# A change to a kernel

A Trainium2 kernel in raw Bass. Each change is traced through the code before it is run; then its result is given, and at the end why.

## The inputs

From the reference program:

~~~python
D_MODEL = 1024
BATCH = 1
SEQ = 512
DEPTH = 1
A_HEADS = 8
A_HEAD_DIM = 128
A_WIDTH = A_HEADS * A_HEAD_DIM
IDX_HEADS = 8
IDX_DIM = 64
TOPK_MAX = 256
Q_BLOCK = 64
B_HEADS = 8
B_KEY_DIM = 128
B_VAL_DIM = 128
B_QK_WIDTH = B_HEADS * B_KEY_DIM
B_V_WIDTH = B_HEADS * B_VAL_DIM
CONV_WIDTH = 4
CHUNK = 64
ROPE_THETA = 500000.0
ROPE_FRACTION = 4
EPS = 1e-6
SPLIT_SIZES = (A_WIDTH, A_WIDTH, A_WIDTH, A_WIDTH,
               IDX_HEADS * IDX_DIM, IDX_DIM, IDX_HEADS,
               B_QK_WIDTH, B_QK_WIDTH, B_V_WIDTH, B_V_WIDTH, B_HEADS, B_HEADS,
               D_MODEL, D_MODEL)
D_IN = 4 * A_WIDTH + IDX_HEADS * IDX_DIM + IDX_DIM + IDX_HEADS + 2 * B_QK_WIDTH + 2 * B_V_WIDTH + 2 * B_HEADS + 2 * D_MODEL
kernel_name = "hybrid_dsa_gdn_gated_merge_block"
_drawn_inputs = setup_inputs
def setup_inputs(seed: int = 0) -> dict:
    key = jax.random.key(seed)
    ks = jax.random.split(key, 20)
    nrm = jax.random.normal
    d = D_MODEL
    conv_ch = 2 * B_QK_WIDTH + B_V_WIDTH
    dt = jnp.exp(jax.random.uniform(ks[10], (DEPTH, B_HEADS), minval=np.log(1e-3), maxval=np.log(1e-1)))
    return {
        "x": nrm(ks[0], (BATCH, SEQ, d), jnp.float32),
        "c": nrm(ks[1], (BATCH, d), jnp.float32),
        "positions": (jnp.arange(SEQ, dtype=jnp.int32)[None, :]
                      + jax.random.randint(ks[2], (BATCH, 1), 0, 1024, dtype=jnp.int32)),
        "w_ada": nrm(ks[3], (DEPTH, d, 3 * d), jnp.float32) * (0.5 * d ** -0.5),
        "b_ada": nrm(ks[4], (DEPTH, 3 * d), jnp.float32) * 0.01,
        "pre_norm_gain": 1.0 + 0.05 * nrm(ks[5], (DEPTH, d), jnp.float32),
        "post_norm_gain": 1.0 + 0.05 * nrm(ks[6], (DEPTH, d), jnp.float32),
        "w_in": nrm(ks[7], (DEPTH, d, D_IN), jnp.float32) * d ** -0.5,
        "idx_k_ln_gain": 1.0 + 0.05 * nrm(ks[8], (DEPTH, IDX_DIM), jnp.float32),
        "idx_k_ln_bias": 0.02 * nrm(ks[9], (DEPTH, IDX_DIM), jnp.float32),
        "dn_conv_w": nrm(ks[11], (DEPTH, CONV_WIDTH, conv_ch), jnp.float32) * CONV_WIDTH ** -0.5,
        "dn_a_log": jnp.log(jax.random.uniform(ks[12], (DEPTH, B_HEADS), minval=1.0, maxval=16.0)),
        "dn_dt_bias": dt + jnp.log(-jnp.expm1(-dt)),
        "dn_norm_gain": 1.0 + 0.05 * nrm(ks[13], (DEPTH, B_VAL_DIM), jnp.float32),
        "w_a_out": nrm(ks[14], (DEPTH, A_WIDTH, d), jnp.float32) * A_WIDTH ** -0.5,
        "w_b_out": nrm(ks[15], (DEPTH, B_V_WIDTH, d), jnp.float32) * B_V_WIDTH ** -0.5,
        "w_o": nrm(ks[16], (DEPTH, d, d), jnp.float32) * d ** -0.5,
    }
def setup_inputs(seed=0):
    import zlib
    import numpy as np
    out = dict(_drawn_inputs(seed))
    spreads = {}
    factors = {'b_ada': 3.62, 'idx_k_ln_gain': 4.176, 'idx_k_ln_bias': 6.978, 'dn_norm_gain': 2.752}
    for name, (base, spread) in spreads.items():
        noise = np.random.default_rng([zlib.crc32(name.encode()), seed]).standard_normal(out[name].shape)
        drawn = base * np.exp(spread * noise) if base else spread * noise
        out[name] = __import__('jax').numpy.asarray(drawn.astype(out[name].dtype))
    for name, factor in factors.items():
        out[name] = (out[name] * factor).astype(out[name].dtype)
    return out
~~~

## The kernel

This version passes the check below. Parts that the changes do not touch are left out, as marked.

~~~python
from contextlib import ExitStack
import numpy as np
import concourse.bass as bass
from concourse import mybir
ALU = mybir.AluOpType
ACT = mybir.ActivationFunctionType
AX_X = mybir.AxisListType.X
F32 = mybir.dt.float32
F32R = mybir.dt.float32r
BF16 = mybir.dt.bfloat16
I32 = mybir.dt.int32
P = 128
D = 1024
S = 512
KT = D // P
NT = S // P
HEADS = 8
HD = 128
IDX_HEADS, IDX_DIM = 8, 64
TOPK = min(256, S // 4)
CONV = 4
THETA = 500000.0
EPS = 1e-6
AW = HEADS * HD
COL_AQ, COL_AK, COL_AV, COL_AZ = 0, AW, 2 * AW, 3 * AW
COL_IQ = 4 * AW
COL_IK = COL_IQ + IDX_HEADS * IDX_DIM
COL_BQ = COL_IK + IDX_DIM + IDX_HEADS
COL_BK, COL_BV, COL_BZ = COL_BQ + AW, COL_BQ + 2 * AW, COL_BQ + 3 * AW
COL_BETA = COL_BQ + 4 * AW
COL_GA = COL_BETA + 2 * HEADS
COL_GB = COL_GA + D
D_IN = COL_GB + D
N_SMALL = IDX_DIM + IDX_HEADS + 2 * HEADS
SM_IW, SM_BETA, SM_DECAY = IDX_DIM, IDX_DIM + IDX_HEADS, IDX_DIM + IDX_HEADS + HEADS
FILL = -1.0e38
TAKEN = -3.0e38
MASKED = -1.0e30
(C_ID, C_TRIU, C_TRIL, C_FILL, C_ONES, C_M16, C_M32, C_MLOW, C_MUP) = range(9)
N_CST = 9
SUB = 16
R_CONV, R_GAIN, R_BADA, R_C = 0, CONV * 24, CONV * 24 + 8, CONV * 24 + 24
R2_LNG, R2_LNB, R2_NG = 0, 1, 2
RING = 4
PROJ_BANKS = 3
OUT_COLS = [0, 128, 384, 256, 512, 640, 896, 768]
UNITS = ([("S", 0), ("K", 0)] + [("K", h) for h in range(1, 6)] + [("I", n) for n in range(4)]
# ... lines 48 to 55 left out
Q_OUT = len(UNITS)
UNITS += [("O", n) for n in range(8)]
N_ROUNDS = 4 * (Q_OUT - 2)
def begins(kind, h):
    return 4 * (UNITS.index((kind, h)) - 2)
def ends_at(kind, h):
    return max(0, begins(kind, h) + 4)
R_DELTA = [begins("Q", h) for h in range(HEADS)]
R_KEY = [ends_at("K", h) for h in range(HEADS)]
R_LOW = [10, 11, 13, 14, 17, 18, 46, 50]
R_GRAM = [13, 15, 17, 19, 22, 26, 74, 90]
R_INV = [25, 97]
R_ROPE = [max(ends_at("AK", h), ends_at("AQ", h)) + 3 for h in range(HEADS)]
R_ATT = [192] + [188 + 16 * h for h in range(1, HEADS)]
R_MIX = [begins("GB", m) for m in range(KT)]
R_MASK = R_DELTA[7] + 14
SO = [0, 128, 384, 768]
PO = [0, 512, 896, 1152]
# ... lines 74 to 88 left out
        half = rot // 2
# ... lines 90 to 96 left out
    def __init__(self, sem, steps):
        self.sem, self.steps, self.made = sem, list(steps), 0
        assert len(set(self.steps)) == len(self.steps)
    def at(self, step, h=0):
        return self.sem, h * len(self.steps) + (self.steps.index(step) + 1)
    def inc(self, step):
        assert self.steps[self.made % len(self.steps)] == step, (step, self.steps[self.made % len(self.steps)])
        self.made += 1
        return self.sem, 1
def build(nc, x, c, positions, w_ada, b_ada, pre_gain, post_gain, w_in, ln_gain, ln_bias, conv_w, a_log, dt_bias,
          norm_gain, w_a_out, w_b_out, w_o, cst_in, cols_in, out):
    with ExitStack() as ctx:
        program(nc, ctx, x, c, positions, w_ada, b_ada, pre_gain, post_gain, w_in, ln_gain, ln_bias, conv_w, a_log,
                dt_bias, norm_gain, w_a_out, w_b_out, w_o, cst_in, cols_in, out)
def program(nc, ctx, x, c, positions, w_ada, b_ada, pre_gain, post_gain, w_in, ln_gain, ln_bias, conv_w, a_log,
            dt_bias, norm_gain, w_a_out, w_b_out, w_o, cst_in, cols_in, out):
    cursor = [-(-nc.sbuf_base // 64) * 64]
    def place(name, shape, dt=F32, at=None):
        size = int(np.prod(shape[1:])) * (2 if dt == BF16 else 4)
        size = -(-size // 64) * 64
        if at is None:
            at = cursor[0]
            cursor[0] += size
        assert at + size <= nc.sbuf_usable_end, (name, at + size, nc.sbuf_usable_end)
        where[name] = at
        return nc.alloc_sbuf_tensor_at(name, list(shape), dt, offset=at)
    where = {}
    ROW = S * 4
# ... lines 125 to 127 left out
    small_cols = place("small_cols", [P, 64])
# ... lines 129 to 131 left out
    nhalf = place("nhalf", [P, 8])
# ... lines 133 to 145 left out
    L = place("L", [P, HEADS, NT, P])
# ... lines 147 to 151 left out
    U = place("U", [P, 2, NT, P])
    T = place("T", [P, NT, P])
# ... lines 154 to 203 left out
    gate = place("gate", [P, D], at=where["binv"])
    ada = [place("ada0", [P, D], at=where["diag"]), place("ada1", [P, D], at=where["tz"] + ROW)]
    x_res = place("x_res", [P, NT, D], at=where["h_hi"])
    out_sb = place("out_sb", [P, NT, D], at=where["h_lo"])
    oscr = place("oscr", [P, NT, 2, S], at=where["kraw"])
# ... lines 209 to 216 left out
    prow = place("prow", [P, P], at=where["w_hi"] + 2 * S * 4)
    prow2 = place("prow2", [3, P], at=where["w_hi"] + 2 * S * 4 + P * 4)
    gc_dram = nc.dram_tensor("gc_rows", (HEADS, S), F32).ap()
    STEP = SUB * P + SUB
    TILE = P // SUB * STEP
    l_dram = nc.dram_tensor("lower_tiles", (HEADS * NT * TILE,), F32).ap()
    inv_dram = nc.dram_tensor("inverse_tiles", (2, 4 * NT * TILE), F32).ap()
    ps = ctx.enter_context(nc.psum_tensor("ps", [P, 8, S], F32))
    def bank(b):
        return ps[:, b, :]
    def tiles(ap):
        return ap.rearrange("p (i f) -> p i f", i=NT)
    ident, triu, ones = cst[:, C_ID, :], cst[:, C_TRIU, :], cst[:, C_ONES, :]
    def over_tiles(block):
        return cst[:, block:block + 1, :].to_broadcast([P, NT, P])
    G, GC, GL, BETA, EGC, EKD, EGL, NBEGC, HBETA, TMP, NBETA = range(11)
    SS, RK, RK2, LCOL, VCOL, KCOL, SSQ, RQ = range(8)
    def gh(slot, h, n=P):
        v = gsc[:, slot, :, h:h + 1]
        return v.to_broadcast([P, NT, n]) if n > 1 else v
    def gcol(slot, h, i):
        return gsc[:, slot, i, h:h + 1]
    def gvec(slot, h):
        return gsc[:, slot, :, h]
    def kcol(slot, h, i):
        return kst[:, slot, h, i:i + 1]
    def per_tile(ap, n=P):
        return ap.unsqueeze(2).to_broadcast([P, NT, n])
    def pcol_at(n, h):
        return pcol[:, 0, n + h:n + h + 1]
    def blk(i):
        return slice(i * P, (i + 1) * P)
    def upper(i):
        return slice(i * P + 64, (i + 1) * P)
    def keys(qt):
        return slice(SO[qt], SO[qt] + (qt + 1) * P)
    def sem(name):
        return ctx.enter_context(nc.semaphore(name))
    def steps(name, names):
        return Steps(sem(name), names)
    s_rows, s_cst, s_pos, s_x, s_sc, s_bc, s_xres, s_out = (sem(n) for n in (
        "rows_loaded", "constants_loaded", "positions_loaded", "x_loaded", "scalars_loaded", "gate_rows_loaded",
        "residual_loaded", "output_stored"))
# ... lines 260 to 287 left out
    LOGITS = [(hd, qt) for hd in range(IDX_HEADS) for qt in (1, 2, 3)]
# ... lines 289 to 318 left out
    a_mask = steps("a_mask", ["m1", "m2", "m3"])
    aq_act, ak_act, av_act, az_act = (steps(n, ["c"]) for n in ("aq_act", "ak_act", "av_act", "az_act"))
    az_dve = steps("az_dve", ["s"])
    rope_dve = steps("rope_dve", ["sh", "ss", "ad"])
    rope_pool = steps("rope_pool", ["cc"])
    attend_pe = steps("attend_pe", ["Vt", "s0", "s1", "s2", "s3", "pt0", "pt1", "pt2", "pt3", "pv"])
    attend_act = steps("attend_act", ["Vt", "e0", "e1", "e2", "e3", "pc0", "pc1", "pc2", "pc3", "hi"])
    attend_dve = steps("attend_dve", ["m0", "m1", "m2", "m3", "nb", "rc", "p0", "p1", "p2", "p3", "oa", "lo"])
    mix_act = steps("mix_act", ["tb", "yhi"])
    mix_dve = steps("mix_dve", ["yb", "ya", "ys", "ylo"])
    gate_dve = steps("gate_dve", [f"g{k}" for k in range(KT)] + ["gate0", "gate1", "gp"])
    gate_pe = steps("gate_pe", ["gate"])
    norm_pe = steps("norm_pe", [f"t{t}" for t in range(NT)])
    norm_act = steps("norm_act", [f"sq{t}" for t in range(NT)])
    norm_pool = steps("norm_pool", [f"{a}{t}" for t in range(NT) for a in ("ms", "rs")])
    norm_dve = steps("norm_dve", [f"{a}{t}" for t in range(NT) for a in ("n", "x")])
    def taken(q):
        kind, n = UNITS[q]
        return {"S": (small_act, "smT"), "K": (key_dve, "3"), "I": (iq_act, "q"), "GA": (ga_act, "t"), "Q": (q_dve, "3"),
                "V": (v_dve, "3"), "Z": (z_dve, "s"), "AQ": (aq_act, "c"), "AK": (ak_act, "c"), "AV": (av_act, "c"),
                "AZ": (az_dve, "s"), "GB": (mix_act, "tb"), "BO": (mix_dve, "yb"), "AO": (mix_dve, "ya")}[kind], n
    def take_wait(eng, q):
        (made, step), n = taken(q)
        eng.wait_ge(*made.at(step, n))
    def unit_bank(kind, h):
        return UNITS.index((kind, h)) % PROJ_BANKS
    def unit_ready(eng, kind, h):
        eng.wait_ge(unit_done, UNITS.index((kind, h)) + 1)
    block = ctx.enter_context(nc.Block())
    @block.sync
    def _(sp):
# ... lines 350 to 361 left out
        sp.dma_start(pos_i[:], positions.to_broadcast([P, S])).then_inc(s_pos, 16)
        sp.dma_start(small_cols[:, 48:56], a_log.rearrange("(a n) -> a n", a=1).to_broadcast([P, 8])).then_inc(s_sc, 16)
        sp.dma_start(small_cols[:, 56:64], dt_bias.rearrange("(a n) -> a n", a=1).to_broadcast([P, 8])).then_inc(s_sc, 16)
        for k in range(KT):
            sp.dma_start(w_ada_sb[:, k, :], w_ada[k * P:(k + 1) * P, 0:2 * D]).then_inc(s_ada[k], 16)
        def columns(w, col):
            return w.rearrange("(k p) n -> p k n", p=P)[:, :, col:col + P]
# ... lines 369 to 372 left out
        FIRST = {"K": COL_BK, "Q": COL_BQ, "V": COL_BV, "Z": COL_BZ, "I": COL_IQ, "GA": COL_GA, "GB": COL_GB, "AQ": COL_AQ,
                 "AK": COL_AK, "AV": COL_AV, "AZ": COL_AZ}
        def load(q):
            kind, n = UNITS[q]
            if kind in FIRST:
                src = columns(w_in, FIRST[kind] + n * P)
            elif kind == "O":
                src = columns(w_o, OUT_COLS[n])
            else:
                src = columns(w_b_out if kind == "BO" else w_a_out, n * P)
            if q >= RING:
                sp.wait_ge(lo_made, q - RING + 1)
            sp.dma_start(raw[:, q % RING, :, :], src).then_inc(s_raw[q % RING], 16)
        def clear():
            sp.wait_ge(*pro_pool.at("zero"))
            for n in range(2):
                sp.dma_start(inv_dram[n].rearrange("(p f) -> p f", p=P), zero[:]).then_inc(s_zero, 16)
        def key_decay(h):
            sp.dma_start(L[:, h].rearrange("p i f -> p (i f)"), gc_dram[h:h + 1, :].to_broadcast([P, S])).then_inc(s_low[h], 16)
        def query_decay(h):
            if h >= 1:
                sp.wait_ge(*q_pool.at("qe", h - 1))
            sp.dma_start(P_b[:], gc_dram[h:h + 1, :].to_broadcast([P, S])).then_inc(s_pb, 16)
        def whole_tiles(ap, h):
            return bass.AP(ap.tensor, ap.offset + h * NT * TILE, [[P, P], [TILE, NT], [1, P]])
        def store_lower(h):
            sp.wait_ge(*gram_dve.at("L", h))
            sp.dma_start(whole_tiles(l_dram, h), L[:, h]).then_inc(s_lst[h], 16)
        def sub_blocks(ap, h, count):
            return bass.AP(ap.tensor, ap.offset + h * NT * TILE, [[STEP, count], [P, SUB], [1, SUB]])
        def lower_blocks(h):
            sp.wait_ge(s_lst[h], 16)
            if h == 4:
                sp.wait_ge(*inv_dve.at(f"r{SUB - 1}", 0))
            sp.dma_start(binv[32 * (h % 4):32 * (h % 4) + 32, 0], sub_blocks(l_dram, h, 32)).then_inc(s_blk[h // 4], 16)
        def store_inverse(b):
            sp.wait_ge(*inv_dve.at("U", b))
            if b == 0:
                sp.wait_ge(s_zero, 2 * 16)
            else:
                sp.wait_ge(s_T, 4 * 16)
                for par in range(2):
                    sp.wait_ge(s_U[par], 2 * 16)
            for n in range(2):
                sp.dma_start(sub_blocks(inv_dram[n], 0, P), binv[:, 1 + n]).then_inc(s_inv[b], 16)
        def load_inverse(h):
            sp.wait_ge(s_inv[h // 4], 2 * 16)
            if h >= 2:
                sp.wait_ge(*scan_pe.at("V3", h - 2))
            sp.dma_start(U[:, h % 2], whole_tiles(inv_dram[1], h % 4)).then_inc(s_U[h % 2], 16)
            if h >= 1:
                sp.wait_ge(*solve_pe.at("dU64", h - 1))
            sp.dma_start(T[:], whole_tiles(inv_dram[0], h % 4)).then_inc(s_T, 16)
        def gate_weights(k):
            if k == 0:
                sp.wait_ge(*attend_pe.at("pv", HEADS - 1))
                sp.wait_ge(*attend_dve.at("lo", HEADS - 1))
            if k >= 2:
                sp.wait_ge(*gate_dve.at(f"g{k - 2}"))
            sp.dma_start(ada[k % 2][:], w_ada[k * P:(k + 1) * P, 2 * D:3 * D]).then_inc(s_gada[k % 2], 16)
        def gate_rows():
            sp.wait_ge(*gate_dve.at(f"g{KT - 1}"))
            sp.dma_start(ada[0][:], b_ada[2 * D:3 * D].rearrange("(a n) -> a n", a=1).to_broadcast([P, D])).then_inc(s_bc, 16)
            sp.dma_start(ada[1][:], post_gain.rearrange("(a n) -> a n", a=1).to_broadcast([P, D])).then_inc(s_bc, 16)
        for q in range(1, RING):
            load(q)
        for r in range(-13, N_ROUNDS + 8):
# ... lines 440 to 458 left out
            for b in range(2):
                if r == R_INV[b] + 9:
                    store_inverse(b)
            for k in range(KT):
                if r == R_MIX[1] + 6 * k:
                    gate_weights(k)
            if r == R_MIX[1] + 6 * KT + 4:
                gate_rows()
            if r == R_MIX[7] + 6:
                unit_ready(sp, "GB", KT - 1)
                sp.dma_start(x_res[:], x.rearrange("(i p) d -> p i d", p=P)).then_inc(s_xres, 16)
        for t in range(NT):
            sp.wait_ge(*norm_dve.at(f"x{t}"))
            sp.dma_start(out[t * P:(t + 1) * P, :], out_sb[:, t, :]).then_inc(s_out, 16)
        sp.wait_ge(s_out, 16 * NT)
    @block.tensor
    def _(pe):
        def project(q, rhs_hi, rhs_lo, ks, m=P):
            slot, out_ap = q % RING, ps[0:m, q % PROJ_BANKS, :]
            for k in ks:
                if k == 0:
                    pe.wait_ge(hi_made, q + 1)
                    pe.wait_ge(lo_made, q + 1)
                pe.matmul(out_ap, w_hi[:, slot, k, 0:m], rhs_hi(k), start=(k == 0), stop=False)
                pe.matmul(out_ap, w_hi[:, slot, k, 0:m], rhs_lo(k), start=False, stop=False)
                mm = pe.matmul(out_ap, w_lo[:, slot, k, 0:m], rhs_hi(k), start=False, stop=(k == KT - 1))
                if k == KT - 1:
                    mm.then_inc(unit_done, 1)
        def h_rhs(k):
            return h_hi[:, k, :]
        def hl_rhs(k):
            return h_lo[:, k, :]
        def part(r):
            q, quarter = r // 4 + 2, r % 4
            kind = UNITS[q][0]
# ... lines 494 to 507 left out
        EARLY = 4
# ... lines 509 to 512 left out
        def condition(ks):
            for k in ks:
                pe.wait_ge(s_ada[k], 16)
                for n in range(4):
                    mm = pe.matmul(bank(2 + n), cb[:, k, :], w_ada_sb[:, k, n * S:(n + 1) * S], start=(k == 0),
                                   stop=(k == KT - 1))
            return mm
# ... lines 520 to 522 left out
        XB = [0, 1, 6, 7]
# ... lines 524 to 573 left out
        def gram(h):
            pe.wait_ge(*key_dve.at("s", h))
            if h == 0:
                pe.wait_ge(*small_dve.at("kx"))
            else:
                pe.wait_ge(*gram_dve.at("L", h - 1))
            if h >= 6:
                pe.wait_ge(*solve_act.at("kd", h - 5))
            for i in range(NT):
                mm = pe.matmul(ps[:, 5, blk(i)], kraw[:, h, blk(i)], kraw[:, h, blk(i)], start=True, stop=True)
            mm.then_inc(*gram_pe.inc("gram"))
# ... lines 585 to 698 left out
        SB = (3, 4, 6, 7)
        def attend(h, rel):
# ... lines 701 to 710 left out
            elif rel in (1, 2):
# ... lines 712 to 721 left out
                for qt in (0, 1) if rel == 1 else (2, 3):
                    n = (qt + 1) * P
                    pe.matmul(ps[:, SB[qt], 0:n], qk[:, 0, blk(qt)], qk[:, 1, 0:n], start=True, stop=True).then_inc(
                        *attend_pe.inc(f"s{qt}"))
            elif rel in (5, 6):
# ... lines 727 to 739 left out
        def gate_sum():
            pe.wait_ge(*gate_dve.at(f"g{KT - 1}"))
            pe.wait_ge(*attend_act.at("pc3", HEADS - 1))
            for n in range(2):
                mm = pe.matmul(bank(3 + n), ones, gate[:, n * S:(n + 1) * S], start=True, stop=True)
            mm.then_inc(*gate_pe.inc("gate"))
        for r in range(N_ROUNDS):
            part(r)
# ... lines 748 to 762 left out
        for g in range(4):
            pair = slice(1, 3) if g % 2 == 0 else slice(0, 4, 3)
            pe.wait_ge(hi_made, Q_OUT + 2 * g + 2)
            pe.wait_ge(lo_made, Q_OUT + 2 * g + 2)
            if g == 0:
                order = ([(t, k) for t in (1, 2, 3) for k in range(KT - 1)] + [(t, KT - 1) for t in (1, 2, 3)]
                         + [(0, k) for k in range(KT)])
                pe.wait_ge(*mix_act.at("tb", KT - 1))
                pe.wait_ge(*gate_dve.at("gate1"))
            else:
                order = [(t, k) for t in range(NT) for k in range(KT)]
            for t, k in order:
                if g == 0 and (t, k) == (1, KT - 1):
                    pe.wait_ge(*mix_act.at("yhi", KT - 1))
                    pe.wait_ge(*mix_dve.at("ylo", KT - 1))
                o_ap = ps[:, 2 * t + g // 2, (g % 2) * 256:(g % 2) * 256 + 256]
                pe.matmul(o_ap, y_hi[k][:, blk(t)], w_hi[:, pair, k, :], start=(k == 0), stop=False)
                pe.matmul(o_ap, y_hi[k][:, blk(t)], w_lo[:, pair, k, :], start=False, stop=False)
                mm = pe.matmul(o_ap, y_lo[k][:, blk(t)], w_hi[:, pair, k, :], start=False, stop=(k == KT - 1))
                if g == 3 and k == KT - 1:
                    mm.then_inc(*norm_pe.inc(f"t{t}"))
            if g < 3:
                mm.then_inc(unit_done, 2)
    @block.scalar
    def _(act):
        def split(q, n=P):
            slot = q % RING
            act.wait_ge(s_raw[slot], (q // RING + 1) * 16 + (16 if slot == 0 else 0))
            if q == 0:
                act.wait_ge(*pro_act.at("cos"))
                act.wait_ge(*pro_act.at("sinI"))
            if q >= RING:
                act.wait_ge(unit_done, q - RING + 1)
            act.activation(w_hi[:, slot, :, 0:n], raw[:, slot, :, 0:n], ACT.Copy).then_inc(hi_made, 1)
        act.wait_ge(s_x, 16)
        for i in range(NT):
            if i > 0:
                act.wait_ge(*pro_act.at(f"ssq{i - 1}"))
            act.activation(xT[:, 0:2, :], x_sb[:, i, :].rearrange("p (a b) -> p a b", a=2), ACT.Square,
                           accum_out=small_cols[:, i:i + 1]).then_inc(*pro_act.inc(f"ssq{i}"))
        act.wait_ge(s_cst, 32)
        act.wait_ge(*pro_dve.at("clampc"))
        for t, name in ((0, "sinA"), (1, "sinI")):
            act.activation(tab_sin[:, t, :], rp[:, 2, t * S:(t + 1) * S], ACT.Sin, scale=cols[:, 2 + t:3 + t]).then_inc(
                *pro_act.inc(name))
        act.activation(tab_cos[:].rearrange("p a b -> p (a b)"), rp[:, 3, :], ACT.Sin).then_inc(*pro_act.inc("cos"))
# ... lines 809 to 817 left out
        def small(r):
# ... lines 819 to 821 left out
            elif r == 1:
                act.wait_ge(*small_dve.at("sm"))
                act.activation(gsc[:, TMP, :, :], sm[:, :, SM_BETA:SM_BETA + HEADS], ACT.Tanh, scale=0.5).then_inc(
                    *small_act.inc("tanh"))
                act.wait_ge(*small_dve.at("az"))
                act.activation(gsc[:, EGC, :, :], gsc[:, EKD, :, :], ACT.Exp, scale=-1.0).then_inc(*small_act.inc("ab"))
                act.wait_ge(s_sc, 32)
                act.activation(small_cols[:, 48:56], small_cols[:, 48:56], ACT.Exp).then_inc(*small_act.inc("na"))
            elif r == 3:
                act.wait_ge(*small_dve.at("sp1"))
# ... lines 832 to 839 left out
        def index_rows(r):
# ... lines 841 to 845 left out
            for m, (hd, qt) in enumerate(LOGITS):
# ... lines 847 to 851 left out
                n = (qt + 1) * P
                act.activation(relu[:, m % 2, 0:n], ps[:, 6 + m % 2, 0:n], ACT.Relu, scale=IDX_DIM ** -0.5).then_inc(
                    *logit_act.inc(f"r{hd}_{qt}"))
        def merge_gate(n):
            unit_ready(act, "GA", n)
            act.activation(th[:, n, :], bank(unit_bank("GA", n)), ACT.Tanh, scale=0.5).then_inc(*ga_act.inc("t"))
        def key(h, rel):
            if rel == 0:
                unit_ready(act, "K", h)
                act.activation(kraw[:, h, :], bank(unit_bank("K", h)), ACT.Copy, scale=pcol_at(R_CONV + 3 * 24 + 8, h)).then_inc(
                    *key_act.inc("tap"))
            elif rel == 2:
                act.wait_ge(*key_dve.at("3", h))
                if h >= 1:
                    act.wait_ge(*key_dve.at("s", h - 1))
                if h >= 6:
                    act.wait_ge(*z_dve.at("s", h - 6))
                act.activation(tz[:, 1, :], kraw[:, h, :], ACT.Tanh, scale=0.5).then_inc(*key_act.inc("tanh"))
        def low_decay(h):
            act.wait_ge(*low_pool.at("m", h))
            for i in range(NT):
                ins = act.activation(L[:, h, i, :], L[:, h, i, :], ACT.Exp, bias=gcol(GC, h, i), scale=-1.0)
            ins.then_inc(*low_act.inc("d"))
        def up_decay(h):
            act.wait_ge(*up_pool.at("y", h))
            act.activation(P_b[:], P_b[:], ACT.Exp).then_inc(*up_act.inc("E"))
            act.wait_ge(*up_pool.at("yup", h))
            act.activation(Dup[:], Dup[:], ACT.Exp).then_inc(*up_act.inc("d"))
# ... lines 880 to 982 left out
        SB = (3, 4, 6, 7)
        def attend(h, rel):
# ... lines 985 to 989 left out
            elif rel == 3:
                act.wait_ge(*attend_dve.at("nb", h))
                for qt in range(NT):
                    act.activation(prob[:, keys(qt)], prob[:, keys(qt)], ACT.Exp, bias=amx[:, 1, qt:qt + 1],
                                   scale=HD ** -0.5, accum_out=amx[:, 2, qt:qt + 1]).then_inc(*attend_act.inc(f"e{qt}"))
            elif rel in (6, 7):
                for kt in (0, 1) if rel == 6 else (2, 3):
# ... lines 997 to 1006 left out
        def mix(m, r):
            if r == ends_at("GB", m):
                unit_ready(act, "GB", m)
                if m == 0:
                    act.wait_ge(*attend_dve.at("m3", HEADS - 1))
                else:
                    act.wait_ge(*mix_dve.at("yb", m - 1))
                act.activation(th_b[:], bank(unit_bank("GB", m)), ACT.Tanh, scale=0.5).then_inc(*mix_act.inc("tb"))
            if r == ends_at("AO", m):
                act.wait_ge(*mix_dve.at("ys", m))
                if m == 0:
                    act.wait_ge(*attend_pe.at("pv", HEADS - 1))
                act.activation(y_hi[m][:], ysum[0][:], ACT.Copy, scale=0.5).then_inc(*mix_act.inc("yhi"))
        for r in range(N_ROUNDS):
            for h in range(HEADS):
# ... lines 1022 to 1034 left out
                if r == R_DELTA[h] - 2:
                    up_decay(h)
            index_rows(r)
            for n in range(KT):
                if r == ends_at("GA", n):
                    merge_gate(n)
                mix(n, r)
            if r % 4 == 1 and RING <= r // 4 + 4 < len(UNITS):
                split(r // 4 + 4)
        mix(KT - 1, N_ROUNDS)
        for q in range(Q_OUT + 2, Q_OUT + 8):
            split(q)
        for t in range(NT):
            act.wait_ge(*norm_pe.at(f"t{t}"))
            act.activation(oscr[:, t, :], ps[:, 2 * t:2 * t + 2, :], ACT.Square,
                           accum_out=small_cols[:, t:t + 1]).then_inc(*norm_act.inc(f"sq{t}"))
    @block.gpsimd
    def _(pool):
        def split(q, n=P):
            slot = q % RING
            pool.wait_ge(hi_made, q + 1)
            if q >= RING:
                pool.wait_ge(unit_done, q - RING + 1)
            pool.tensor_tensor(w_lo[:, slot, :, 0:n], raw[:, slot, :, 0:n], w_hi[:, slot, :, 0:n].bitcast(F32),
                               ALU.subtract).then_inc(lo_made, 1)
        pool.memset(nhalf[:], -0.5).then_inc(*pro_pool.inc("half"))
        pool.memset(eps_k[:], 4.0 * EPS).then_inc(*pro_pool.inc("eps_k"))
        pool.wait_ge(*pro_pool.at("eps_k"))
        pool.wait_ge(s_x, 16)
        for i in range(NT):
            pool.wait_ge(*pro_act.at(f"ssq{i}"))
        pool.tensor_scalar(small_cols[:, 4:8], small_cols[:, 0:4], 1.0 / D, EPS, ALU.mult, ALU.add).then_inc(
            *pro_pool.inc("ms"))
        pool.wait_ge(*pro_pool.at("ms"))
        pool.tensor_tensor(small_cols[:, 4:8], small_cols[:, 4:8], nhalf[:, 0:4], ALU.pow).then_inc(*pro_pool.inc("rstd"))
        pool.wait_ge(*pro_act.at("cos"))
        pool.wait_ge(*pro_act.at("sinI"))
# ... lines 1072 to 1076 left out
        pool.wait_ge(*pro_act.at("hi7"))
        pool.wait_ge(lo_made, RING)
        pool.memset(kpad[64:P, 0, :], 0.0).then_inc(*pro_pool.inc("kpadE"))
        pool.wait_ge(*pro_pool.at("kpadE"))
# ... lines 1081 to 1083 left out
        def small(r):
            if r == 1:
                pool.wait_ge(*small_dve.at("var"))
                pool.tensor_scalar(small_cols[:, 40:44], small_cols[:, 36:40], 1.0 / IDX_DIM, EPS, ALU.mult, ALU.add).then_inc(
                    *small_pool.inc("ms"))
                pool.wait_ge(*small_pool.at("ms"))
                pool.tensor_tensor(small_cols[:, 40:44], small_cols[:, 40:44], nhalf[:, 0:4], ALU.pow).then_inc(
                    *small_pool.inc("rstd"))
        def index_rows(n):
            pool.wait_ge(*iq_dve.at("sh", n))
            pool.wait_ge(*iq_act.at("q", n))
            pool.tensor_tensor(iq[:, n, :], iq[:, n, :], tab_cos[:, 1, :], ALU.mult).then_inc(*iq_pool.inc("cc"))
        def low_decay(h):
            pool.wait_ge(s_low[h], 16)
            pool.tensor_tensor(L[:, h], L[:, h], over_tiles(C_MLOW), ALU.add).then_inc(*low_pool.inc("m"))
        def up_decay(h):
            pool.wait_ge(s_pb, (h + 1) * 16)
            if h >= 1:
                pool.wait_ge(*solve_dve.at("A", h - 1))
            pool.tensor_tensor(Dup[:], tiles(P_b[:]), gh(GC, h, P), ALU.subtract).then_inc(*up_pool.inc("y"))
            pool.wait_ge(*up_pool.at("y", h))
            pool.tensor_tensor(Dup[:], Dup[:], over_tiles(C_MUP), ALU.add).then_inc(*up_pool.inc("yup"))
        def gram(h):
            pool.wait_ge(*gram_dve.at("L", h))
            pool.tensor_tensor(kst[:, RK, h, :], kst[:, SS, h, :], nhalf[:, 0:NT], ALU.pow).then_inc(*gram_pool.inc("rk"))
            pool.wait_ge(*gram_pool.at("rk", h))
            pool.tensor_tensor(kst[:, VCOL, h, :], kst[:, RK, h, :], gvec(HBETA, h), ALU.mult).then_inc(*gram_pool.inc("vcol"))
            pool.tensor_tensor(kst[:, KCOL, h, :], kst[:, RK2, h, :], gvec(NBEGC, h), ALU.mult).then_inc(*gram_pool.inc("kcol"))
        def query(h, rel):
# ... lines 1113 to 1121 left out
            elif rel == 11:
                pool.wait_ge(*solve_act.at("ssq", h))
                pool.tensor_tensor(kst[:, RQ, h, :], kst[:, SSQ, h, :], eps_k[:], ALU.add).then_inc(*q_pool.inc("eps"))
                pool.wait_ge(*q_pool.at("eps", h))
                pool.tensor_tensor(kst[:, RQ, h, :], kst[:, RQ, h, :], nhalf[:, 0:NT], ALU.pow).then_inc(*q_pool.inc("rq"))
        def scan(h):
            rq, f = kst[:, RQ, h, :], fo[:, h, 1, :]
# ... lines 1129 to 1131 left out
            pool.wait_ge(*scan_act.at("so", h))
            pool.tensor_tensor(f, f, fo[:, h, 0, :], ALU.mult).then_inc(*scan_pool.inc("ms"))
            pool.wait_ge(*scan_pool.at("ms", h))
            pool.tensor_scalar(f, f, 1.0 / HD, EPS * HD, ALU.mult, ALU.add).then_inc(*scan_pool.inc("ms2"))
            pool.wait_ge(*scan_pool.at("ms2", h))
            pool.tensor_tensor(f, f, nhalf[:, 0:NT], ALU.pow).then_inc(*scan_pool.inc("rs"))
            pool.wait_ge(*scan_pool.at("rs", h))
            pool.tensor_tensor(f, f, rq, ALU.mult).then_inc(*scan_pool.inc("f"))
        def rope(h):
            pool.wait_ge(*rope_dve.at("sh", h))
            pool.tensor_tensor(qk2[h % 2][0:32, :, :], qk2[h % 2][0:32, :, :],
                               tab_cos[0:32, 0:1, :].to_broadcast([32, 2, S]), ALU.mult).then_inc(*rope_pool.inc("cc"))
# ... lines 1144 to 1153 left out
                if r == R_DELTA[h] - 3:
                    up_decay(h)
                if r == R_ROPE[h] + 1:
                    rope(h)
            for n in range(4):
                if r == ends_at("I", n) + 1:
                    index_rows(n)
            if r % 4 == 1 and RING <= r // 4 + 4 < len(UNITS):
                split(r // 4 + 4)
        for q in range(Q_OUT + 2, Q_OUT + 8):
            split(q)
        for t in range(NT):
            pool.wait_ge(*norm_act.at(f"sq{t}"))
            pool.tensor_scalar(small_cols[:, 8 + t:9 + t], small_cols[:, t:t + 1], 1.0 / D, EPS, ALU.mult,
                               ALU.add).then_inc(*norm_pool.inc(f"ms{t}"))
            pool.wait_ge(*norm_pool.at(f"ms{t}"))
            pool.tensor_tensor(small_cols[:, 8 + t:9 + t], small_cols[:, 8 + t:9 + t], nhalf[:, 0:1], ALU.pow).then_inc(
                *norm_pool.inc(f"rs{t}"))
    @block.vector
    def _(dve):
        dve.wait_ge(*pro_pe.at("rows2T"))
        dve.tensor_copy(pcol[:, 0, :], ps[:, 2, 0:P]).then_inc(*pro_dve.inc("pcol"))
        dve.tensor_copy(pcol[:, 1, 0:3], ps[:, 2, P:P + 3]).then_inc(*pro_dve.inc("pcol2"))
        dve.wait_ge(*pro_dve.at("pcol"))
        dve.tensor_copy(cb[:], pcol[:, 0, R_C:R_C + KT].unsqueeze(2).to_broadcast([P, KT, P])).then_inc(*pro_dve.inc("cb"))
        dve.wait_ge(*pro_dve.at("pcol2"))
        dve.tensor_scalar(small_cols[:, 44:45], pcol[:, 1, R2_NG:R2_NG + 1], 0.5, None, ALU.mult).then_inc(
            *pro_dve.inc("hgain"))
        dve.wait_ge(s_pos, 16)
        dve.tensor_copy(pos_f[:], pos_i[:]).then_inc(*pro_dve.inc("posf"))
# ... lines 1184 to 1186 left out
        for t, name in ((0, "angA"), (1, "angI")):
            dve.tensor_scalar(rp[:, 0, t * S:(t + 1) * S], pos_f[:], cols[:, t:t + 1], None, ALU.mult).then_inc(
                *pro_dve.inc(name))
        dve.wait_ge(*pro_dve.at("angI"))
        magic = 1.5 * 2.0 ** 23
        dve.tensor_scalar(turns, ang, 1.0 / (2 * np.pi), magic, ALU.mult, ALU.add).then_inc(*pro_dve.inc("turns"))
        dve.wait_ge(*pro_dve.at("turns"))
        dve.tensor_scalar(turns, turns, magic, None, ALU.subtract).then_inc(*pro_dve.inc("whole"))
        c1 = 6.28125
        c2 = float(np.float32(np.round((2 * np.pi - c1) * 2.0 ** 22) / 2.0 ** 22))
# ... lines 1197 to 1204 left out
        dve.wait_ge(*pro_dve.at("r3"))
        dve.tensor_scalar(rc, r, np.pi / 2, None, ALU.add).then_inc(*pro_dve.inc("rc"))
        dve.wait_ge(*pro_dve.at("rc"))
        dve.tensor_scalar(turns, rc, np.pi, -2 * np.pi, ALU.is_gt, ALU.mult).then_inc(*pro_dve.inc("wrap"))
# ... lines 1209 to 1215 left out
        for i in range(NT):
            dve.tensor_scalar(x_sb[:, i, :], x_sb[:, i, :], small_cols[:, 4 + i:5 + i], None, ALU.mult).then_inc(
                *pro_dve.inc(f"xn{i}"))
        for k in range(0, KT, 2):
# ... lines 1220 to 1224 left out
        for b in range(16):
            dve.tensor_tensor_reduce(scratch16[:, b, :], ps[:, 2 + b // 4, blk(b % 4)], ident, 1.0, 0.0, ALU.mult, ALU.add,
                                     small_cols[:, 8 + b:9 + b]).then_inc(*pro_dve.inc(f"m{b}"))
        dve.wait_ge(*pro_dve.at("m15"))
        dve.tensor_tensor(small_cols[:, 8:24], small_cols[:, 8:24], pcol[:, 0, R_BADA:R_BADA + 16], ALU.add).then_inc(
            *pro_dve.inc("mb"))
        dve.wait_ge(*pro_dve.at("mb"))
# ... lines 1232 to 1362 left out
        def taps(made, acts, y, src, j, h):
            for n in (1, 2, 3):
                dve.wait_ge(*(acts.at("tap", h) if n == 1 else made.at(str(n - 1), h)))
                dve.scalar_tensor_tensor(out=y[:, n:S], in0=src[:, 0:S - n], scalar=pcol_at(R_CONV + (3 - n) * 24 + j * 8, h),
                                         in1=y[:, n:S], op0=ALU.mult, op1=ALU.add).then_inc(*made.inc(str(n)))
        def swish(made, acts, y, t, h):
            dve.wait_ge(*acts.at("tanh", h))
            dve.scalar_tensor_tensor(out=y, in0=t, scalar=1.0, in1=y, op0=ALU.add, op1=ALU.mult).then_inc(*made.inc("s"))
        def key(h, rel):
            if rel == 0:
                taps(key_dve, key_act, kraw[:, h, :], bank(unit_bank("K", h)), 1, h)
            elif rel == 3:
                swish(key_dve, key_act, kraw[:, h, :], tz[:, 1, :], h)
# ... lines 1376 to 1394 left out
            dve.tensor_scalar(kst[:, SS, h, :], kst[:, SS, h, :], 4.0 * EPS, None, ALU.add).then_inc(*gram_dve.inc("eps"))
# ... lines 1396 to 1438 left out
                dve.tensor_tensor(intra[:, par], tiles(bank(4)), Dup[:], ALU.mult).then_inc(*solve_dve.inc("A"))
# ... lines 1440 to 1498 left out
        SB = (3, 4, 6, 7)
# ... lines 1500 to 1528 left out
        def mix(m, r):
            if r == ends_at("BO", m):
                unit_ready(dve, "BO", m)
                dve.wait_ge(*mix_act.at("tb", m))
                dve.scalar_tensor_tensor(out=ysum[1][:], in0=th_b[:], scalar=1.0, in1=bank(unit_bank("BO", m)), op0=ALU.add,
                                         op1=ALU.mult).then_inc(*mix_dve.inc("yb"))
            if r == ends_at("AO", m):
                unit_ready(dve, "AO", m)
                if m >= 1:
                    dve.wait_ge(*mix_act.at("yhi", m - 1))
                    dve.wait_ge(*mix_dve.at("ylo", m - 1))
                dve.wait_ge(*ga_act.at("t", m))
                dve.scalar_tensor_tensor(out=ysum[0][:], in0=th[:, m, :], scalar=1.0, in1=bank(unit_bank("AO", m)), op0=ALU.add,
                                         op1=ALU.mult).then_inc(*mix_dve.inc("ya"))
                dve.wait_ge(*mix_dve.at("ya", m))
                dve.tensor_tensor(ysum[0][:], ysum[0][:], ysum[1][:], ALU.add).then_inc(*mix_dve.inc("ys"))
                dve.wait_ge(*mix_act.at("yhi", m))
                dve.scalar_tensor_tensor(out=y_lo[m][:], in0=ysum[0][:], scalar=0.5, in1=y_hi[m][:].bitcast(F32),
                                         op0=ALU.mult, op1=ALU.subtract).then_inc(*mix_dve.inc("ylo"))
        def gate_rows(r):
            for k in range(KT):
                if r == R_MIX[1] + 6 * k + 4:
                    dve.wait_ge(s_gada[k % 2], (k // 2 + 1) * 16)
                    w = pcol[:, 0, R_C + k:R_C + k + 1]
                    if k == 0:
                        ins = dve.tensor_scalar(gate[:], ada[0][:], w, None, ALU.mult)
                    else:
                        dve.wait_ge(*gate_dve.at(f"g{k - 1}"))
                        ins = dve.scalar_tensor_tensor(out=gate[:], in0=ada[k % 2][:], scalar=w, in1=gate[:], op0=ALU.mult,
                                                       op1=ALU.add)
                    ins.then_inc(*gate_dve.inc(f"g{k}"))
            if r == R_MIX[1] + 6 * KT + 10:
                dve.wait_ge(*gate_pe.at("gate"))
                dve.wait_ge(s_bc, 32)
                for n in range(2):
                    half = slice(n * S, (n + 1) * S)
                    dve.tensor_tensor(gate[:, half], bank(3 + n), ada[0][:, half], ALU.add).then_inc(
                        *gate_dve.inc(f"gate{n}"))
                dve.wait_ge(*gate_dve.at("gate1"))
                dve.tensor_tensor(gate[:], gate[:], ada[1][:], ALU.mult).then_inc(*gate_dve.inc("gp"))
        for r in range(N_ROUNDS):
            for h in range(HEADS):
# ... lines 1571 to 1586 left out
            for h in range(HEADS):
                select(h, r - R_DELTA[h])
            if r == R_MASK:
                for qt in (1, 2, 3):
                    dve.wait_ge(*top_dve.at(f"take{qt - 1}1", HEADS - 1))
                    dve.tensor_scalar(score[:, keys(qt)], score[:, keys(qt)], 2.0 * FILL, MASKED, ALU.is_gt,
                                      ALU.mult).then_inc(*a_mask.inc(f"m{qt}"))
            for m in range(KT):
                mix(m, r)
            gate_rows(r)
        mix(KT - 1, N_ROUNDS)
        dve.wait_ge(*gate_dve.at("gp"))
        dve.wait_ge(s_xres, 16)
        for t in range(NT):
            dve.wait_ge(*norm_pool.at(f"rs{t}"))
            dve.scalar_tensor_tensor(out=out_sb[:, t, :], in0=ps[:, 2 * t:2 * t + 2, :].rearrange("p a b -> p (a b)"),
                                     scalar=small_cols[:, 8 + t:9 + t], in1=gate[:], op0=ALU.mult, op1=ALU.mult).then_inc(
                *norm_dve.inc(f"n{t}"))
            dve.wait_ge(*norm_dve.at(f"n{t}"))
            dve.tensor_tensor(out_sb[:, t, :], out_sb[:, t, :], x_res[:, t, :], ALU.add).then_inc(*norm_dve.inc(f"x{t}"))
NAMES = ["x", "c", "positions", "w_ada", "b_ada", "pre_norm_gain", "post_norm_gain", "w_in", "idx_k_ln_gain",
         "idx_k_ln_bias", "dn_conv_w", "dn_a_log", "dn_dt_bias", "dn_norm_gain", "w_a_out", "w_b_out", "w_o"]
def kernel(**inputs):
    import concourse.bacc as bacc
    from concourse.bass_utils import run_bass_kernel_spmd
    nc = bacc.Bacc("TRN2", target_bir_lowering=False, num_devices=1)
    arrays, args = {}, []
    def add(name, a):
        a = np.ascontiguousarray(a)
        arrays[f"in_{name}"] = a
        args.append(nc.dram_tensor(f"in_{name}", a.shape, mybir.dt.from_np(a.dtype), kind="ExternalInput").ap())
    for name in NAMES:
        a = np.asarray(inputs[name])
        add(name, a if name in ("c", "positions") else a[0])
    for name, a in zip(("masks", "rotary"), constants()):
        add(name, a)
    args.append(nc.dram_tensor("out", (S, D), F32, kind="ExternalOutput").ap())
    build(nc, *args)
    r = run_bass_kernel_spmd(nc, [arrays], core_ids=[0])
    return r.results[0]["out"].reshape(1, S, D)
~~~

## The check

Each version is built for the chip and then run in the instruction-level simulator with its race detector on. The run must end, and the outputs must be finite and agree with the reference within bounds. A version can fail by a data race, a semaphore race, a deadlock, NaN or inf, wrong values, a read of memory that it has not written, or a refusal by the build. The simulator fills memory that was never written with NaN and refuses most reads of bytes that still belong to an earlier tile. The race detector takes semaphore waits and drains, with what follows from them, as order. Queue order serves between TensorE's matmuls and transposes, except in the row-tile case below; on another engine it does not order a compute instruction's write after an earlier compute instruction's read, whatever the distance. It also counts as data races, when nothing orders them, two engines on one PSUM bank and 32-partition quadrant, reads included; two matmuls from different row tiles of one tiling mode into one bank and quadrant; and two Pool instructions in which different Q7 cores both read or both write the same 16 partitions, the cores being counted from each operand's start partition. A wait on an engine's compute instruction covers its earlier compute instructions. Most reads of SBUF or PSUM bytes last written under another tensor's name are refused, padding included.

## Change 1, to the kernel above

~~~diff
--- before.py
+++ after.py
@@ -226,6 +226,8 @@
         return ps[:, b, :]
     def tiles(ap):
         return ap.rearrange("p (i f) -> p i f", i=NT)
+    def o_row(t):
+        return ps[:, 2 * t:2 * t + 2, :].rearrange("p a b -> p (a b)")
     ident, triu, ones = cst[:, C_ID, :], cst[:, C_TRIU, :], cst[:, C_ONES, :]
     def over_tiles(block):
         return cst[:, block:block + 1, :].to_broadcast([P, NT, P])
@@ -328,10 +330,13 @@
     mix_dve = steps("mix_dve", ["yb", "ya", "ys", "ylo"])
     gate_dve = steps("gate_dve", [f"g{k}" for k in range(KT)] + ["gate0", "gate1", "gp"])
     gate_pe = steps("gate_pe", ["gate"])
-    norm_pe = steps("norm_pe", [f"t{t}" for t in range(NT)])
-    norm_act = steps("norm_act", [f"sq{t}" for t in range(NT)])
-    norm_pool = steps("norm_pool", [f"{a}{t}" for t in range(NT) for a in ("ms", "rs")])
-    norm_dve = steps("norm_dve", [f"{a}{t}" for t in range(NT) for a in ("n", "x")])
+    norm_pe = steps("norm_pe", [f"{a}{t}" for a in "ABC" for t in range(NT)])
+    norm_act = steps("norm_act", [f"{a}{t}" for a in "ABC" for t in range(NT)])
+    norm_pool = steps("norm_pool", [f"{a}{t}" for t in range(NT) for a in ("AB", "eps")]
+                      + [f"{a}{t}" for t in range(NT) for a in ("ms", "rs")])
+    norm_dve = steps("norm_dve", [f"{a}{t}" for a in "AB" for t in range(NT)]
+                     + [f"{a}{t}" for t in range(NT) for a in ("C", "x0", "x1")])
+    O_COLS = {"A": slice(0, 512), "B": slice(512, 768), "C": slice(768, 1024)}
     def taken(q):
         kind, n = UNITS[q]
         return {"S": (small_act, "smT"), "K": (key_dve, "3"), "I": (iq_act, "q"), "GA": (ga_act, "t"), "Q": (q_dve, "3"),
@@ -468,9 +473,10 @@
                 unit_ready(sp, "GB", KT - 1)
                 sp.dma_start(x_res[:], x.rearrange("(i p) d -> p i d", p=P)).then_inc(s_xres, 16)
         for t in range(NT):
-            sp.wait_ge(*norm_dve.at(f"x{t}"))
-            sp.dma_start(out[t * P:(t + 1) * P, :], out_sb[:, t, :]).then_inc(s_out, 16)
-        sp.wait_ge(s_out, 16 * NT)
+            for n in range(2):
+                sp.wait_ge(*norm_dve.at(f"x{n}{t}"))
+                sp.dma_start(out[blk(t), n * S:(n + 1) * S], out_sb[:, t, n * S:(n + 1) * S]).then_inc(s_out, 16)
+        sp.wait_ge(s_out, 16 * 2 * NT)
     @block.tensor
     def _(pe):
         def project(q, rhs_hi, rhs_lo, ks, m=P):
@@ -775,13 +781,16 @@
                 if g == 0 and (t, k) == (1, KT - 1):
                     pe.wait_ge(*mix_act.at("yhi", KT - 1))
                     pe.wait_ge(*mix_dve.at("ylo", KT - 1))
+                if g == 3 and k == 0:
+                    pe.wait_ge(*norm_act.at(f"B{t}"))
+                    pe.wait_ge(*norm_dve.at(f"B{t}"))
                 o_ap = ps[:, 2 * t + g // 2, (g % 2) * 256:(g % 2) * 256 + 256]
                 pe.matmul(o_ap, y_hi[k][:, blk(t)], w_hi[:, pair, k, :], start=(k == 0), stop=False)
                 pe.matmul(o_ap, y_hi[k][:, blk(t)], w_lo[:, pair, k, :], start=False, stop=False)
                 mm = pe.matmul(o_ap, y_lo[k][:, blk(t)], w_hi[:, pair, k, :], start=False, stop=(k == KT - 1))
-                if g == 3 and k == KT - 1:
-                    mm.then_inc(*norm_pe.inc(f"t{t}"))
-            if g < 3:
+                if g > 0 and k == KT - 1:
+                    mm.then_inc(*norm_pe.inc(f"{' ABC'[g]}{t}"))
+            if g == 0:
                 mm.then_inc(unit_done, 2)
     @block.scalar
     def _(act):
@@ -791,7 +800,9 @@
             if q == 0:
                 act.wait_ge(*pro_act.at("cos"))
                 act.wait_ge(*pro_act.at("sinI"))
-            if q >= RING:
+            if q - RING >= Q_OUT + 2:
+                act.wait_ge(*norm_pe.at(f"A{NT - 1}"))
+            elif q >= RING:
                 act.wait_ge(unit_done, q - RING + 1)
             act.activation(w_hi[:, slot, :, 0:n], raw[:, slot, :, 0:n], ACT.Copy).then_inc(hi_made, 1)
         act.wait_ge(s_x, 16)
@@ -1044,16 +1055,20 @@
         mix(KT - 1, N_ROUNDS)
         for q in range(Q_OUT + 2, Q_OUT + 8):
             split(q)
-        for t in range(NT):
-            act.wait_ge(*norm_pe.at(f"t{t}"))
-            act.activation(oscr[:, t, :], ps[:, 2 * t:2 * t + 2, :], ACT.Square,
-                           accum_out=small_cols[:, t:t + 1]).then_inc(*norm_act.inc(f"sq{t}"))
+        for n, part in enumerate("ABC"):
+            for t in range(NT):
+                act.wait_ge(*norm_pe.at(f"{part}{t}"))
+                at = oscr[:, t, :, :].rearrange("p a b -> p (a b)")[:, O_COLS[part]]
+                act.activation(at, o_row(t)[:, O_COLS[part]], ACT.Square, scale=1.0 / 32.0,
+                               accum_out=small_cols[:, 4 * n + t:4 * n + t + 1]).then_inc(*norm_act.inc(f"{part}{t}"))
     @block.gpsimd
     def _(pool):
         def split(q, n=P):
             slot = q % RING
             pool.wait_ge(hi_made, q + 1)
-            if q >= RING:
+            if q - RING >= Q_OUT + 2:
+                pool.wait_ge(*norm_pe.at(f"A{NT - 1}"))
+            elif q >= RING:
                 pool.wait_ge(unit_done, q - RING + 1)
             pool.tensor_tensor(w_lo[:, slot, :, 0:n], raw[:, slot, :, 0:n], w_hi[:, slot, :, 0:n].bitcast(F32),
                                ALU.subtract).then_inc(lo_made, 1)
@@ -1163,12 +1178,19 @@
         for q in range(Q_OUT + 2, Q_OUT + 8):
             split(q)
         for t in range(NT):
-            pool.wait_ge(*norm_act.at(f"sq{t}"))
-            pool.tensor_scalar(small_cols[:, 8 + t:9 + t], small_cols[:, t:t + 1], 1.0 / D, EPS, ALU.mult,
-                               ALU.add).then_inc(*norm_pool.inc(f"ms{t}"))
+            acc = small_cols[:, 16 + t:17 + t]
+            pool.wait_ge(*norm_act.at(f"B{t}"))
+            pool.tensor_tensor(acc, small_cols[:, t:t + 1], small_cols[:, 4 + t:5 + t], ALU.add).then_inc(
+                *norm_pool.inc(f"AB{t}"))
+            pool.wait_ge(*norm_pool.at(f"AB{t}"))
+            pool.tensor_scalar(acc, acc, EPS, None, ALU.add).then_inc(*norm_pool.inc(f"eps{t}"))
+        for t in range(NT):
+            acc = small_cols[:, 16 + t:17 + t]
+            pool.wait_ge(*norm_act.at(f"C{t}"))
+            pool.wait_ge(*norm_pool.at(f"eps{t}"))
+            pool.tensor_tensor(acc, acc, small_cols[:, 8 + t:9 + t], ALU.add).then_inc(*norm_pool.inc(f"ms{t}"))
             pool.wait_ge(*norm_pool.at(f"ms{t}"))
-            pool.tensor_tensor(small_cols[:, 8 + t:9 + t], small_cols[:, 8 + t:9 + t], nhalf[:, 0:1], ALU.pow).then_inc(
-                *norm_pool.inc(f"rs{t}"))
+            pool.tensor_tensor(acc, acc, nhalf[:, 0:1], ALU.pow).then_inc(*norm_pool.inc(f"rs{t}"))
     @block.vector
     def _(dve):
         dve.wait_ge(*pro_pe.at("rows2T"))
@@ -1596,14 +1618,24 @@
             gate_rows(r)
         mix(KT - 1, N_ROUNDS)
         dve.wait_ge(*gate_dve.at("gp"))
+        def gated(part, t):
+            dve.wait_ge(*norm_act.at(f"{part}{t}"))
+            dve.tensor_tensor(out_sb[:, t, O_COLS[part]], o_row(t)[:, O_COLS[part]], gate[:, O_COLS[part]], ALU.mult).then_inc(
+                *norm_dve.inc(f"{part}{t}"))
+        for part in "AB":
+            for t in range(NT):
+                gated(part, t)
         dve.wait_ge(s_xres, 16)
         for t in range(NT):
+            gated("C", t)
             dve.wait_ge(*norm_pool.at(f"rs{t}"))
-            dve.scalar_tensor_tensor(out=out_sb[:, t, :], in0=ps[:, 2 * t:2 * t + 2, :].rearrange("p a b -> p (a b)"),
-                                     scalar=small_cols[:, 8 + t:9 + t], in1=gate[:], op0=ALU.mult, op1=ALU.mult).then_inc(
-                *norm_dve.inc(f"n{t}"))
-            dve.wait_ge(*norm_dve.at(f"n{t}"))
-            dve.tensor_tensor(out_sb[:, t, :], out_sb[:, t, :], x_res[:, t, :], ALU.add).then_inc(*norm_dve.inc(f"x{t}"))
+            for n in range(2):
+                if n == 1:
+                    dve.wait_ge(*norm_dve.at(f"C{t}"))
+                half = slice(n * S, (n + 1) * S)
+                dve.scalar_tensor_tensor(out=out_sb[:, t, half], in0=out_sb[:, t, half], scalar=small_cols[:, 16 + t:17 + t],
+                                         in1=x_res[:, t, half], op0=ALU.mult, op1=ALU.add).then_inc(
+                    *norm_dve.inc(f"x{n}{t}"))
 NAMES = ["x", "c", "positions", "w_ada", "b_ada", "pre_norm_gain", "post_norm_gain", "w_in", "idx_k_ln_gain",
          "idx_k_ln_bias", "dn_conv_w", "dn_a_log", "dn_dt_bias", "dn_norm_gain", "w_a_out", "w_b_out", "w_o"]
 def kernel(**inputs):
~~~

### Trace

1. The diff, hunk by hunk.
   - `o_row(t)`: a flat 1024-column view of PSUM banks 2t and 2t+1.
   - Step lists: `norm_pe`, `norm_act`, `norm_pool` and `norm_dve` are renamed and extended, and `O_COLS` is added.
   - SP: two half-row stores per tile, with the final wait at 128.
   - PE: g=3 waits for `B{t}` from ACT and DVE; g=1..3 increment `norm_pe`; `unit_done` rises only in g=0.
   - ACT and Pool `split`: q >= Q_OUT+6 waits on `norm_pe` A3.
   - ACT tail: squares in three parts, scale 1/32, sums in `small_cols` 0..11.
   - Pool tail: partial sums in columns 16..19.
   - DVE tail: multiply by `gate` in three parts, then one fused scale-and-add per half.

2. Do the step lists match issue order, given the assert in `inc`? `norm_pe` is A0..A3, B0..B3, C0..C3. PE at g=1 runs t=0..3 and increments at k=7 with `' ABC'[1]` = A; g=2 gives B and g=3 gives C. ACT runs part-major, as its list does. Pool lists AB0, eps0, ..., AB3, eps3, then ms0, rs0, ..., ms3, rs3, and its two loops issue exactly that. DVE lists A0..A3, B0..B3, then C0, x00, x10, C1, x01, x11 and so on; `x{n}{t}` yields those strings, all distinct. Every assert holds.

3. Does anything still need the removed `unit_done` increments? After g=0 it stands at Q_OUT+2. Splits Q_OUT+4 and Q_OUT+5 ask for Q_OUT+1 and Q_OUT+2, both reached. Splits Q_OUT+6 and Q_OUT+7 formerly asked for Q_OUT+3 and Q_OUT+4, and now take the first branch, since q-4 is Q_OUT+2 and Q_OUT+3. The printed `load` waits on `lo_made`, while `unit_ready` names projection units only. No printed waiter is stranded.

4. Is A3 late enough for those weight slots? Slots of Q_OUT+2 and Q_OUT+3 are read in g=1, whose last matmul is t=3, k=7, which carries A3. Matmuls complete in program order by the Trainium skill's TensorE page, so A3 covers all g=1 reads. ACT overwriting `w_hi` must also follow Pool's read of it: PE waited for `lo_made` Q_OUT+4 before g=1, so A3 carries that too.

5. Deadlock at g=3? PE needs `hi_made` and `lo_made` at Q_OUT+8, which come from splits that need only A3 and the raw loads. Loads for Q_OUT+6 and +7 need `lo_made` Q_OUT+3 and +4. ACT then does A0..A3 and B0..B3, fed by g=1 and g=2. DVE does A and B after `gp`, needing nothing from g=3. So `B{t}` on both semaphores is reached before g=3 touches tile t. Pool's AB loop needs only ACT's B parts, and its second loop the C parts. `gp` needs the gate sum, issued before g=0. There is no cycle.

6. Bank conflicts, by hand. g=0 and g=1 write bank 2t; g=2 and g=3 write bank 2t+1.
   - A0: ACT reads bank 0 while PE writes bank 2 in g=1, and no PE write to bank 0 follows.
   - DVE's A0 waits on `norm_act` A0, so the two readers are ordered.
   - B0: ACT then DVE read bank 1, while PE is on banks 3, 5 and 7.
   - At g=3, t=0, PE waits for both B0 values before writing bank 1. At t=3 the same pair protects bank 7.
   - C0: ACT reads bank 1 after `norm_pe` C0, when PE is on bank 3; DVE follows ACT.

   Each engine pair on each bank has an edge.

7. Could starting g=1 or g=3 damage finished columns? The PSUM page says a first matmul clears the bank's written-bits, not its data. g=0's columns have finished accumulating when g=1 starts in that bank, and g=2's when g=3 starts. The values stay.

8. `x00` reads `out_sb[:, 0, 0:512]` with no printed `norm_dve` A0 wait beside it. Is it ordered? It waits for `norm_pool` rs0, which follows `norm_act` C0, then `norm_pe` C0, and PE issued that group after waiting for `norm_dve` B0. B0 covers A0 on the same engine. For t=3 the chain is rs3, C3, PE, B3. The second half waits for C{t}, which is later than B{t}. Both reads are ordered after their writers.

9. Output stores: SP waits `x0{t}` and reads columns 0:512 while DVE may write 512:1024 of the tile. The bytes are disjoint. Eight stores of 16 total 128, matching `16 * 2 * NT`.

10. `small_cols` reuse. Columns 4..11 and 16..19 held the first norm factor and modulation terms, which served the early prologue. PE's projections depend on the resulting h, and ACT's tail follows PE's A0. Pool follows ACT's B0. Columns 0..3, 4..7, 8..11 and 16..19 are disjoint, and 44 onward is untouched. Each Pool in-place step waits on its predecessor: AB, eps, ms, rs. DVE reads 16+t after rs{t}.

11. Arithmetic: (o/32)² summed over 512+256+256 columns is the mean over 1024. Adding EPS and raising to -0.5 gives the former factor. The output is (o·gate)·rs + x, as before up to rounding.

12. Earlier writes to aliased space. `out_sb` is 16 KiB over `h_lo`, also 8·512·4 = 16 KiB. DVE now writes it during g=1..2; `norm_act` A0 follows PE A0, hence every projection reading `h_lo`. `oscr` over `kraw` is likewise written from A0 on. Does `y_hi` or `y_lo`, read through g=3, share those bytes? Their placements are left out. The earlier program already wrote tiles 0 to 2 of both areas while PE could still read y for later tiles, which argues against sharing there; tile 3 is not closed by that, and no printed line shows it shared.

13. Operand legality: ACT and DVE read fp32 PSUM, within one bank per access; DVE takes one PSUM input in `gated` and none in the fused step. Pool touches only SBUF, all 128 partitions. `gate` is read after `gp`, and `x_res` after `s_xres`.

14. Weighing: no printed line yields a fault. The riskiest new access is PE's g=3 write into bank 2t+1 after its B half was read; the two waits on `B{t}` close it. Next is the in-place `x0` read, closed through rs{t} and those same waits. The residue is the unseen placement of y against the last tile of `out_sb` and `oscr`. The forecast is that the version passes.

Verdict before the run: it passes the check (chance of passing: 88 in 100).

### Result

The version passed the check. It also gave the right result on a Trainium2 chip.

## Why change 1 passed

A near version deadlocked:

~~~text
DeadlockException: Deadlock detected!
simulate(): machine quiescent with 14 timeline(s) still parked — deadlock:
  Core 0: ACT is stuck at I-6373 (Activation, kernel.py:805): unit_done (Sem150) is 103 and must be >= 104. Everything found on this core that adds to it has run; PE I-4771 (Matmult, kernel.py:790) is the last in program order.
  Core 0: PE is stuck at I-4970 (EventSemaphore, just before kernel.py:788): hi_made (Sem148) is 107 and must be >= 109. ACT I-6373 (Activation, kernel.py:805) would add 1, but ACT is stuck at it; 1 more instruction would add to it.
~~~

From that version to this one:

~~~diff
--- before.py
+++ after.py
@@ -801,5 +801,7 @@
                 act.wait_ge(*pro_act.at("cos"))
                 act.wait_ge(*pro_act.at("sinI"))
-            if q >= RING:
+            if q - RING >= Q_OUT + 2:
+                act.wait_ge(*norm_pe.at(f"A{NT - 1}"))
+            elif q >= RING:
                 act.wait_ge(unit_done, q - RING + 1)
             act.activation(w_hi[:, slot, :, 0:n], raw[:, slot, :, 0:n], ACT.Copy).then_inc(hi_made, 1)
@@ -1065,5 +1067,7 @@
             slot = q % RING
             pool.wait_ge(hi_made, q + 1)
-            if q >= RING:
+            if q - RING >= Q_OUT + 2:
+                pool.wait_ge(*norm_pe.at(f"A{NT - 1}"))
+            elif q >= RING:
                 pool.wait_ge(unit_done, q - RING + 1)
             pool.tensor_tensor(w_lo[:, slot, :, 0:n], raw[:, slot, :, 0:n], w_hi[:, slot, :, 0:n].bitcast(F32),
~~~

Moving the completion increments of g=1 and g=2 to `norm_pe` leaves `if g == 0:` as the only output group that raises `unit_done`. That semaphore therefore stops at Q_OUT+2, which the message shows as 103.

The last weight splits must not depend on more. In the near version `elif q >= RING` was still `if q >= RING` for every q, so split 107 (Q_OUT+6) asked for `q - RING + 1` = 104. ACT parked with `hi_made` at 107, and PE parked at g=3, whose wait `Q_OUT + 2 * g + 2` is 109. The missing increment could never come. In the starting kernel `if g < 3:` supplied it.

Here `if q - RING >= Q_OUT + 2:` sends splits 107 and 108, on ACT and on Pool, to `norm_pe.at(f"A{NT - 1}")`. A3 sits on the last g=1 matmul. MATMULs complete in program order, as the Trainium skill's TensorE page states, so A3 also means that both old weight slots have been read. A3 needs only splits up to Q_OUT+3, so no cycle forms.

The deciding rule is in the code: a wait value must be reachable from the increments that remain. The message confirms it.

The trace in hindsight. The forecast was right. Steps 3 to 5 decided it: `unit_done` ends at Q_OUT+2, splits Q_OUT+4 and Q_OUT+5 ask for no more than that, and the last two take A3, which comes after the final reads of their slots. Two statements of timing are false, though the conclusions drawn from them hold. Step 6 has ACT read bank 0 while PE writes bank 2 in g=1, and step 12 has DVE write `out_sb` during g=1..2. ACT's tail follows its splits of Q_OUT+6 and Q_OUT+7, which wait for A3, so `norm_act` A0, and DVE's A0 after it, start only when g=1 is complete. Step 12 rested on left-out placements of `y_hi` and `y_lo`. The passing check and the correct chip result settle its open doubt about the last tile of `out_sb` and `oscr` for this version.

To carry over. When a change moves completion increments from a shared counter to a new semaphore, compute the counter's new final value and compare it with every remaining wait, the last ring-slot refills on each engine included. Then check that the replacement step follows the last read of the slot it frees.
